# A change to a kernel

A Trainium2 kernel in raw Bass. Each change is traced through the code before it is run; then its result is given, and at the end why.

## The inputs

From the reference program:

~~~python
D_MODEL = 1024
BATCH = 1
SEQ = 1024
DEPTH = 1
DEC_BATCH = 1
DEC_SEQ = 256
PAST_LEN = 128
F32 = jnp.float32
HEAD_DIM = 64
MIX_WIDTH = D_MODEL
N_HEADS_A = MIX_WIDTH // (2 * HEAD_DIM)
WIDTH_A = N_HEADS_A * HEAD_DIM
N_HEADS_B = MIX_WIDTH // (2 * HEAD_DIM)
N_KV_B = N_HEADS_B // 4
WIDTH_B = N_HEADS_B * HEAD_DIM
KV_WIDTH_B = N_KV_B * HEAD_DIM
IN_COLS = 3 * WIDTH_A + WIDTH_B + 2 * KV_WIDTH_B
SPLITS = (WIDTH_A, 2 * WIDTH_A, 3 * WIDTH_A, 3 * WIDTH_A + WIDTH_B, 3 * WIDTH_A + WIDTH_B + KV_WIDTH_B)
DILATED_PATTERNS = ((128, 1), (512, 4), (2048, 16))
ROPE_THETA = 500000.0
ROPE_DIMS_A = HEAD_DIM // 4
AXIAL_THETA = 10000.0
GRID_W = 64
Q_BLOCK = 128
N_GROUPS = 4
EXPERTS_PER_GROUP = 8
N_EXPERTS = N_GROUPS * EXPERTS_PER_GROUP
TOP_K_IN_GROUP = 2
D_EXPERT = D_MODEL // 2
MOE_BLOCK = 128
EPS = 1e-6
NEG = -1e30
kernel_name = 'hybrid_dilated_axial_hmoe_encoder'
_drawn_inputs = setup_inputs
def setup_inputs(seed: int = 0) -> dict:
    key = jax.random.key(seed)
    ks = jax.random.split(key, 26)
    D = D_MODEL
    nrm = jax.random.normal
    return {
        'x_prompt': nrm(ks[0], (BATCH, SEQ, D), F32),
        'x_sample': nrm(ks[1], (DEC_BATCH, DEC_SEQ, D), F32),
        'c_prompt': nrm(ks[2], (BATCH, D), F32),
        'c_sample': nrm(ks[3], (DEC_BATCH, D), F32),
        'ln1_g': 1.0 + 0.05 * nrm(ks[4], (DEPTH, D), F32),
        'ln2_g': 1.0 + 0.05 * nrm(ks[5], (DEPTH, D), F32),
        'w_ada': 0.5 * D ** -0.5 * nrm(ks[6], (DEPTH, D, 6 * D), F32),
        'b_ada': 0.02 * nrm(ks[7], (DEPTH, 6 * D), F32),
        'w_in': D ** -0.5 * nrm(ks[8], (DEPTH, D, IN_COLS), F32),
        'w_out': MIX_WIDTH ** -0.5 * nrm(ks[9], (DEPTH, MIX_WIDTH, D), F32),
        'qn_g': 1.0 + 0.05 * nrm(ks[10], (DEPTH, HEAD_DIM), F32),
        'kn_g': 1.0 + 0.05 * nrm(ks[11], (DEPTH, HEAD_DIM), F32),
        'on_a_g': 1.0 + 0.05 * nrm(ks[12], (DEPTH, WIDTH_A), F32),
        'on_b_g': 1.0 + 0.05 * nrm(ks[13], (DEPTH, WIDTH_B), F32),
        'w_rg': D ** -0.5 * nrm(ks[14], (DEPTH, D, N_GROUPS), F32),
        'b_rg': 0.01 * nrm(ks[15], (DEPTH, N_GROUPS), F32),
        'w_re': D ** -0.5 * nrm(ks[16], (DEPTH, D, N_EXPERTS), F32),
        'b_re': 0.01 * nrm(ks[17], (DEPTH, N_EXPERTS), F32),
        'w1': D ** -0.5 * nrm(ks[18], (DEPTH, N_EXPERTS, D, D_EXPERT), F32),
        'w3': D ** -0.5 * nrm(ks[19], (DEPTH, N_EXPERTS, D, D_EXPERT), F32),
        'w2': D_EXPERT ** -0.5 * nrm(ks[20], (DEPTH, N_EXPERTS, D_EXPERT, D), F32),
        'lnf_g': 1.0 + 0.05 * nrm(ks[21], (D,), F32),
        'w_adaf': 0.5 * D ** -0.5 * nrm(ks[22], (D, 2 * D), F32),
        'b_adaf': 0.02 * nrm(ks[23], (2 * D,), F32),
    }
def setup_inputs(seed=0):
    import zlib
    import numpy as np
    out = dict(_drawn_inputs(seed))
    spreads = {}
    factors = {'ln1_g': 4.974,
     'ln2_g': 3.299,
     'qn_g': 8.0,
     'kn_g': 8.0,
     'on_a_g': 4.43,
     'on_b_g': 4.625,
     'b_rg': 37.895,
     'b_re': 8.0}
    for name, (base, spread) in spreads.items():
        noise = np.random.default_rng([zlib.crc32(name.encode()), seed]).standard_normal(out[name].shape)
        drawn = base * np.exp(spread * noise) if base else spread * noise
        out[name] = jnp.asarray(drawn.astype(out[name].dtype))
    for name, factor in factors.items():
        out[name] = (out[name] * factor).astype(out[name].dtype)
    return out
~~~

## The kernel

This version passes the check below. Parts that the changes do not touch are left out, as marked.

~~~python
from contextlib import ExitStack
import numpy as np
import concourse.bass as bass
from concourse import mybir
F32 = mybir.dt.float32
F32R = mybir.dt.float32r
BF16 = mybir.dt.bfloat16
I32 = mybir.dt.int32
ALU = mybir.AluOpType
ACT = mybir.ActivationFunctionType
AX = mybir.AxisListType
P = 128
D = 1024
KC = D // P
S0, S1 = 1024, 256
T = S0 + S1
NT = T // P
NT0 = S0 // P
HD = 64
NHA = NHB = 8
NKVB = 2
NKH = NHA + NKVB
WA = NHA * HD
IN_COLS = 3 * WA + WA + 2 * NKVB * HD
EPS = 1e-6
NG, EPG, NE, FE = 4, 8, 32, 512
HALF = 512
SCALE = HD ** -0.5
VW = HD + 1
BW = HD + 2
VA = NHA * VW
WIN = 256
NOV = (2 * T) // P - 1
NBLK = NE + NOV
NRAW, NEXTRA = 12, 8
BLOCKS = [(0, 512), (512, 1024), (1024, 1536), (1536, 2048), (2048, 2304)]
class Steps:
    def __init__(self, eng, sem):
        self.eng, self.sem, self.base, self.n = eng, sem, 0, 0
# ... lines 40 to 44 left out
    def enter(self, i, per):
        self.kept, self.per = self.base + self.n, per
        self.base, self.n = i * per + self.kept, 0
    def leave(self, times):
        assert self.n == self.per, (self.n, self.per)
        self.base, self.n = self.kept + times * self.per, 0
class Memory:
    def __init__(self, nc, ctx, prefix):
        self.nc, self.ctx, self.prefix, self.owned = nc, ctx, prefix, []
        ctx.callback(self.release)
# ... lines 55 to 58 left out
    def sb(self, name, shape, dt=F32):
        return self.ctx.enter_context(self.nc.sbuf_tensor(f"{self.prefix}_{name}", shape, dt))
    def ps(self, name, shape=(P, 512), dt=F32):
        return self.ctx.enter_context(self.nc.psum_tensor(f"{self.prefix}_{name}", list(shape), dt))
    def sem(self, name):
        self.owned.append(self.nc.alloc_semaphore(f"{self.prefix}_{name}"))
        return self.owned[-1]
    def sems(self, name, n):
        return [self.sem(f"{name}{i}") for i in range(n)]
def make_identity(nc, eng, ident, sem):
    eng.memset(ident[:], 0.0).then_inc(sem, 1)
# ... lines 70 to 148 stand in the diff
                act.copy(w_hi[:, k, half * WHALF:(half + 1) * WHALF], wraw[:, n % NW, :]).then_inc(hi_ready, 1)
# ... lines 150 to 250 stand in the diff
                    sp.wait_ge(h_ready, t + 1)
# ... lines 252 to 271 stand in the diff
            for n in range(4):
                sp.wait_ge(stored[n], 16 * (NT + 1))
            sp.wait_ge(stored[4], 32 * (NT + 1))
        @block.gpsimd
        def _(pool):
            pool.memset(neghalf[:], -0.5)
            pool.memset(eps[:], EPS)
            pool.memset(values[:], 1.0)
            make_identity(nc, pool, ident, const_made)
            def rstd_of(t, b):
                pool.wait_ge(ss_ready, t + 1)
# ... lines 283 to 290 stand in the diff
                    w = (8, NKVB)[j]
                    pool.wait_ge(reduced, 2 * t + j + 1)
                    pool.tensor_tensor(ms8[:, 0:w], ss8[:, 0:w], eps[:, 0:w], ALU.add).then_inc(ms8_ready, 1)
# ... lines 294 to 299 stand in the diff
                act.wait_ge(x_loaded[b], (u + 1) * 16)
                if not isinstance(t, int) or t:
                    act.wait_ge(tp_ready, t)
                act.activation(h[:], x[:, b, :], ACT.Square, scale=D ** -0.5, accum_out=ss[:, b:b + 1]).then_inc(ss_ready, 1)
            def split_hi(t, b):
                act.wait_ge(tp_ready, t + 1)
                act.copy(hT_hi[:, b].rearrange("p k t -> p (k t)")[:, 0:HALF], tp[:, 0:HALF])
                act.copy(hT_hi[:, b].rearrange("p k t -> p (k t)")[:, HALF:D], tp[:, HALF:D]).then_inc(hi_ready, 1)
            square(0, 0, 0)
            split_hi(0, 0)
            def body(t, b, u, s_next, last):
                if not last:
                    square(t + 1, 1 - b, u + b)
                for n in order(last):
                    lo, hi = BLOCKS[n]
                    act.wait_ge(proj_ready[n], t + 1)
                    act.wait_ge(stored[n], (t + 1) * (16 if n < 4 else 32))
# ... lines 317 to 323 stand in the diff
                        act.activation(sq[:, 0:w], pp[n][:, 0:w], ACT.Square, scale=HD ** -0.5).then_inc(squared[n], 1)
                    if n == 2 and not last:
                        split_hi(t + 1, 1 - b)
            for n in range(5):
                act.sem_inc(stored[n], 16 if n < 4 else 32)
            act.sem_inc(staged[4], 1)
            tiles(act, body)
        @block.vector
        def _(dve):
            own = Steps(dve, dve_own)
            def make_h(t, b, u, s):
                dve.wait_ge(rstd_ready, t + 1)
                dve.wait_ge(mods_loaded, 64 + 32 * s)
                dve.scalar_tensor_tensor(out=h[:], in0=x[:, b, :], scalar=rstd[:, b:b + 1], in1=a1[:], op0=ALU.mult,
                                         op1=ALU.mult).then_inc(h_mul, 1)
                dve.wait_ge(h_mul, t + 1)
                dve.tensor_tensor(h[:], h[:], sh1[:], ALU.add).then_inc(h_ready, 1)
            def split_lo(t, b):
                dve.wait_ge(hi_ready, t + 1)
# ... lines 343 to 349 stand in the diff
                dve.wait_ge(copied[n], t + 2)
                dve.wait_ge(staged[(4, 0)[n]], t + 1 + int(last and n == 0))
                dve.wait_ge(rope_loaded[b], (u + 1) * 16)
                dve.tensor_tensor(a, v[:, :, 0:16], cos, ALU.mult)
                dve.tensor_tensor(c[:, :, 0:8], v[:, :, 8:16], sin[:, :, 0:8], ALU.mult)
                own.did(dve.tensor_tensor(c[:, :, 8:16], v[:, :, 0:8], sin[:, :, 8:16], ALU.mult))
                own.wait()
                dve.tensor_tensor(v[:, :, 0:16], a, c, ALU.add).then_inc(staged[n], 1)
            def norm_b(t, b, u, n, last):
# ... lines 359 to 365 stand in the diff
                dve.wait_ge(rs8_ready, 2 * t + j + 1)
                dve.wait_ge(staged[3 if j else 4 if last else 1], t + 1)
                own.did(dve.tensor_tensor(v3, v3, rs8[:, 0:H].unsqueeze(2).to_broadcast([P, H, HD]), ALU.mult))
                own.wait()
                own.did(dve.tensor_tensor(v3, v3, gqk[:, j, :].unsqueeze(1).to_broadcast([P, H, HD]), ALU.mult))
                own.wait()
                cos = rope[:, b, 32:96].unsqueeze(1).to_broadcast([P, H, HD])
                sin = rope[:, b, 96:160].rearrange("p (a c d) -> p a c d", a=2, c=2)
                v5 = v.rearrange("p (h a c d) -> p h a c d", a=2, c=2, d=16)
                s5 = sq[:, 0:W].rearrange("p (h a c d) -> p h a c d", a=2, c=2, d=16)
                dve.tensor_tensor(t1[:, 0:W].rearrange("p (h d) -> p h d", d=HD), v3, cos, ALU.mult)
                for c in range(2):
                    step = dve.tensor_tensor(s5[:, :, :, c, :], v5[:, :, :, 1 - c, :],
                                             sin[:, :, c, :].unsqueeze(1).to_broadcast([P, H, 2, 16]), ALU.mult)
# ... lines 380 to 396 stand in the diff
                pe.wait_ge(h_ready, t + 1)
                if not isinstance(t, int) or t:
                    pe.wait_ge(hT_ready, t)
# ... lines 400 to 405 stand in the diff
                pe.sem_inc(bank_read[n], 1)
            def body(t, b, u, s_next, last):
                pe.wait_ge(hT_ready, t + 1)
                for n in order(last):
                    lo, hi = BLOCKS[n]
                    pe.wait_ge(bank_read[n], t + 1)
                    for k in range(KC):
                        for a, w in ((hT_hi, w_hi), (hT_hi, w_lo), (hT_lo, w_hi)):
                            mm = pe.matmul(pp[n][:, 0:hi - lo], a[:, b, k, :], w[:, k, lo:hi],
                                           start=(k == 0 and w is w_hi and a is hT_hi),
                                           stop=(k == KC - 1 and a is hT_lo))
# ... lines 417 to 422 stand in the diff
    HP, STEPS = NHA // 2, NT0 + 1
    LAST = NHA * STEPS
    PAD = 64
    KW = PAD + S0 + PAD + S1
    SAMPLE = PAD + S0 + PAD
    NGR = STEPS
    with ExitStack() as ctx:
# ... lines 430 to 449 left out
        q_loaded, k_loaded, stored = m.sems("q_loaded", HP), m.sems("k_loaded", HP), m.sems("stored", 2)
# ... lines 451 to 460 left out
        def _(sp):
            def load_heads(hp):
                cols = slice(hp * P, (hp + 1) * P)
# ... lines 464 to 503 left out
        def _(pool):
# ... lines 505 to 508 left out
            for h in range(NHA):
                cols = slice(h * HD, (h + 1) * HD)
# ... lines 511 to 530 left out
        def _(act):
            def split_hi(h):
                cols = slice(h * HD, (h + 1) * HD)
# ... lines 534 to 568 left out
            def keep_turned_b(i):
# ... lines 570 to 575 left out
                dst = kT_b if what == "k" else kL_b
# ... lines 577 to 661 left out
        def _(pe):
# ... lines 663 to 692 left out
            def scores(n):
# ... lines 694 to 699 left out
                for x in range(2):
                    if i == NT0:
                        rows, keys = slice(S0 + x * P, S0 + (x + 1) * P), slice(SAMPLE, SAMPLE + WIN)
                    elif x == 0:
                        rows, keys = slice(i * P, (i + 1) * P), slice(i * P, i * P + WIN)
                    else:
                        g, c = divmod(i, 4)
                        rows, keys = slice(g * 512 + c, (g + 1) * 512, 4), slice(PAD + c, PAD + S0, 4)
# ... lines 708 to 718 left out
            def values(n):
# ... lines 720 to 757 left out
def stage_grouped(nc, kT, kL, v2, parts0, qT0, ident_f, ident, fold, q_dram, branches, o_dram):
    near_dram, far_dram = branches
    G = NHB // NKVB
    UNITS = [(t, kv) for t in range(NT) for kv in range(NKVB)]
    STEPS = [(u, hh) for u, (t, _) in enumerate(UNITS) for hh in (range(G) if t < NT0 else (None,))]
    LAST, NU = len(STEPS), len(UNITS)
# ... lines 764 to 767 left out
    with ExitStack() as ctx:
# ... lines 769 to 788 left out
        tp_ready, hi_kept, lo_kept = m.sems("tp_ready", 2), m.sems("hi_kept", 2), m.sems("lo_kept", 2)
        q_loaded, stored, joined, parts_loaded = (m.sems("q_loaded", 2), m.sems("stored", 2), m.sems("joined", 2),
                                                  m.sems("parts_loaded", 2))
# ... lines 792 to 1107 left out
        w_hi, w_lo = m.sb("w_hi", [P, KC, D], F32R), m.sb("w_lo", [P, KC, D], F32R)
        wraw, o, x = ring[:, 0:KC, :], ring[:, KC:KC + 2, :], ring[:, KC + 2:KC + 4, :]
# ... lines 1110 to 1117 left out
        ident = m.sb("ident", [P, P])
# ... lines 1119 to 1128 left out
        raw_loaded, o_loaded, x_loaded = m.sems("raw_loaded", KC), m.sems("o_loaded", 2), m.sems("x_loaded", 2)
        yp_ready = m.sems("yp_ready", 2)
        block = ctx.enter_context(nc.Block())
        LOOPS = 3
        def tiles(eng, body):
            body(0, 0, 0, 0)
            with eng.Fori(0, LOOPS) as i:
                body(2 * i + 1, 1, i, 0)
                body(2 * i + 2, 0, i + 1, 0)
            for t in range(2 * LOOPS + 1, NT):
                body(t, t % 2, t // 2, int(t >= NT0))
# ... lines 1140 to 1146 left out
            def load_mods(s):
                for dst, v in ((g1, 2), (sh2, 3), (a2, 4)):
                    sp.dma_start(dst[:], mods[s, v, :].unsqueeze(0).to_broadcast([P, D])).then_inc(mods_loaded, 16)
# ... lines 1150 to 1161 left out
            def body(t, b, u, s):
                if not isinstance(t, int) or t + 2 < NT:
                    sp.wait_ge(x1_ready, t + 1)
                    sp.sem_inc(carried, 1)
                    load(t + 2, b)
                sp.wait_ge(h2_ready, t + 1)
                sp.dma_start(h2_dram[bass.ts(t, P), :], h2[:]).then_inc(h2_stored, 16)
                if isinstance(t, int) and t == NT0 - 1:
                    load_mods(1)
# ... lines 1171 to 1185 left out
            def body(t, b, u, s):
                pool.wait_ge(ss_ready, t + 1)
                pool.tensor_tensor(ms[:], ss[:], eps[:], ALU.add).then_inc(ms_ready, 1)
                pool.wait_ge(ms_ready, t + 1)
                pool.tensor_tensor(rstd[:], ms[:], neghalf[:], ALU.pow).then_inc(rstd_ready, 1)
# ... lines 1191 to 1209 left out
            def body(t, b, u, s):
                if not is_last(t):
                    split_hi(t + 1, 1 - b)
                if not isinstance(t, int) or t:
                    keep_h2T(t - 1)
                act.wait_ge(x1_ready, t + 1)
                act.sem_inc(carried, 1)
                act.activation(sq[:], x1[:, bass.ts(t, D)], ACT.Square, scale=D ** -0.5, accum_out=ss[:]).then_inc(ss_ready, 1)
# ... lines 1218 to 1226 left out
            def split_lo(t, b):
                dve.wait_ge(oT_hi_ready, t + 1)
                dve.tensor_tensor(oT_lo[:, b].rearrange("p k t -> p (k t)"), tp[:],
                                  oT_hi[:, b].rearrange("p k t -> p (k t)").bitcast(F32), ALU.subtract).then_inc(oT_ready, 1)
# ... lines 1231 to 1305 left out
def stage_route(nc, extra, extra_loaded, w2, w3, logits, gates, slots, tokens, overflow):
    NCH, CONSTS = 2, 12
# ... lines 1308 to 1328 left out
        before = m.sb("before", [P, NT + 1, NE], BF16)
# ... lines 1330 to 1334 left out
        slot = m.sb("slot", [P, NCH, NT])
        pp = m.ps("pp", (P, (NT + 1) * NE))
        tp = m.ps("tp")
        own_sem, consts, subbed, exped, d_ready, e_ready, sel_ready, pos_ready, places_ready, tokens_ready = (
            m.sem(n) for n in ("own", "consts", "subbed", "exped", "d_ready", "e_ready", "sel_ready", "pos_ready",
                               "places_ready", "tokens_ready"))
# ... lines 1341 to 1474 left out
def stage_experts(nc, raw, raw_loaded, extra, extra_loaded, tokens, h2_dram, w1, w3, w2, y_dram):
    FC = FE // P
    CH, NSPL = D, 6
    with ExitStack() as ctx:
        m = Memory(nc, ctx, "exp")
        w_hi, w_lo = m.sb("w_hi", [P, NSPL, CH], F32R), m.sb("w_lo", [P, NSPL, CH], F32R)
        rows = m.sb("rows", [P, 2], I32)
# ... lines 1482 to 1486 left out
        ident = m.sb("ident", [P, P])
        pa, pb, thp = m.ps("pa"), m.ps("pb"), m.ps("thp")
        py, txp = m.ps("py", (P, D)), m.ps("txp", (P, D))
# ... lines 1490 to 1493 left out
        x_loaded = m.sems("x_loaded", 2)
        block = ctx.enter_context(nc.Block())
        LOOPS = (NE - 6) // 2
        def experts(eng, body, tail=None):
# ... lines 1498 to 1563 left out
            def body(e, b, turn):
                if more(e, 2):
                    pool.wait_ge(tx_ready, e + 1)
                    pool.sem_inc(carried, 1)
                    gather(e + 2, b)
# ... lines 1569 to 1622 left out
        def _(dve):
            def split_lo(e, c):
                to, _ = place(e, c, NSPL)
                dve.wait_ge(hi_done, number(e, c) + 1)
                dve.tensor_tensor(w_lo[:, to, :], raw_at(e, c)[0], w_hi[:, to, :].bitcast(F32), ALU.subtract).then_inc(lo_done, 1)
# ... lines 1628 to 1642 left out
            def body(e, b, turn):
                for c in chunks(e):
                    split_lo(e, c)
                    if first(e) and c == 3:
                        split_xT(0, 0)
                    if c == 2 and not first(e):
                        gate_up(e - 1)
                    if c == 5:
                        split_hT(e - 1)
                    if c == 8 and more(e, 1):
                        split_xT(e + 1, 1 - b)
# ... lines 1654 to 1720 left out
def stage_overflow(nc, tokens, overflow, h2_dram, w1, w3, w2, y_dram):
    FC = FE // P
    with ExitStack() as ctx:
        m = Memory(nc, ctx, "ovf")
        w1_sb, w3_sb, w2_sb = m.sb("w1", [P, KC, FE]), m.sb("w3", [P, KC, FE]), m.sb("w2", [P, FC, D])
        rows = m.sb("rows", [P, 1], I32)
        xg, xT = m.sb("xg", [P, D]), m.sb("xT", [P, KC, P])
        u, hm, hT, y = m.sb("u", [P, FE]), m.sb("hm", [P, FE]), m.sb("hT", [P, FC, P]), m.sb("y", [P, D])
        ident = m.sb("ident", [P, P])
        pa, pb, thp = m.ps("pa"), m.ps("pb"), m.ps("thp")
        py, txp = m.ps("py", (P, D)), m.ps("txp", (P, D))
# ... lines 1732 to 1745 left out
            def body(j):
                sp.wait_ge(y_stored, 16 * (j + 1))
                sp.sem_inc(carried, 1)
                e = sp.value_load(overflow[0:1, bass.ds(j, 1)], min_val=0, max_val=NE - 1)
                for dst, w, k in ((w1_sb, w1, KC), (w3_sb, w3, KC), (w2_sb, w2, FC)):
                    sp.dma_start(dst[:].rearrange("p k n -> p (k n)"),
                                 w[bass.ds(e, 1)].rearrange("e (p k) n -> (e p) (k n)", k=k)).then_inc(w_loaded, 16)
                sp.wait_ge(y_kept, j + 1)
                sp.sem_inc(carried, 1)
                sp.dma_start(y_dram[bass.ts(NE + j, P), :], y[:]).then_inc(y_stored, 16)
                sp.wait_ge(y_stored, 16 * (j + 2))
                sp.sem_inc(carried, 1)
# ... lines 1758 to 1761 left out
            def body(j):
                pool.wait_ge(y_stored, 16 * (j + 1))
                pool.sem_inc(carried, 1)
                pool.tensor_copy(rows[:], tokens[:, bass.ds(NE + j, 1)]).then_inc(rows_ready, 1)
                pool.wait_ge(rows_ready, j + 1)
                pool.sem_inc(carried, 1)
                pool.indirect_dma_start(xg[:], None, h2_dram, bass.IndirectOffsetOnAxis(ap=rows[:], axis=0)
                                        ).then_inc(x_loaded, 16)
# ... lines 1770 to 1772 left out
            def body(j):
                act.wait_ge(ab_ready, 2 * j + 1)
                act.activation(u[:], pa[:], ACT.Silu).then_inc(silued, 1)
                act.wait_ge(y_ready, j + 1)
                act.copy(y[:], py[:]).then_inc(y_kept, 1)
# ... lines 1778 to 1780 left out
            def body(j):
                dve.wait_ge(tx_ready, j + 1)
                dve.tensor_copy(xT[:].rearrange("p k t -> p (k t)"), txp[:]).then_inc(xT_ready, 1)
                dve.wait_ge(ab_ready, 2 * j + 2)
                dve.wait_ge(silued, j + 1)
                dve.tensor_tensor(hm[:], u[:], pb[:], ALU.mult).then_inc(hm_ready, 1)
                dve.wait_ge(th_ready, j + 1)
                dve.tensor_copy(hT[:].rearrange("p k t -> p (k t)"), thp[:]).then_inc(hT_ready, 1)
# ... lines 1789 to 1814 left out
def stage_combine(nc, gates, slots, x1, y_dram, mods, out):
    NY, NM, AHEAD = 3, 3, 4
    with ExitStack() as ctx:
# ... lines 1818 to 1822 left out
        rows = m.sb("rows", [P, NT, 2], I32)
        ident, gate = m.sb("ident", [P, P]), m.sb("gate", [P, NT, 2, P])
        mix = [m.ps(f"mix{i}", (P, D)) for i in range(NM)]
        names = ("eps_made", "id_made", "rows_ready", "gate_ready", "mixed", "gated", "x2_ready", "ms_ready", "rstd_ready", "scaled", "res_ready")
        (eps_made, id_made, rows_ready, gate_ready, mixed, gated, x2_ready, ms_ready, rstd_ready, scaled, res_ready) = (m.sem(n) for n in names)
        y_loaded = m.sems("y_loaded", NT)
        stored, g2_loaded, last_loaded = m.sems("stored", 2), m.sems("g2_loaded", 2), m.sems("last_loaded", 2)
# ... lines 1830 to 1833 left out
        def _(sp):
            def load_mods(s, which):
                for dst, v in which:
                    sp.dma_start(dst[:, s, :], mods[s, v, :].unsqueeze(0).to_broadcast([P, D])).then_inc(
                        (g2_loaded if dst is g2 else last_loaded)[s], 16)
# ... lines 1839 to 1925 left out
def hybrid_encoder_kernel(nc, x_all, c_all, ln1_g, ln2_g, w_ada, b_ada, w_in, w_out, qn_g, kn_g, on_a_g, on_b_g,
                          w_rg, b_rg, w_re, b_re, w1, w3, w2, lnf_g, w_adaf, b_adaf, rope_tab, count_tab, out):
    def scratch(name, shape):
        return nc.dram_tensor(name, shape, F32, kind="Internal").ap()
    mods = scratch("mods", (2, 8, D))
    q, k, v = scratch("q", (T, WA + NHB * HD)), scratch("k", (T, NKH * HD)), scratch("v", (T, VA + NKVB * HD))
    branches = scratch("near", (T, NHA, BW)), scratch("far", (S0, NHA, BW))
    o, h2 = scratch("o", (T, D)), scratch("h2", (T, D))
    y = scratch("y", (NBLK * P, D))
# ... lines 1935 to 1942 stand in the diff
        partsB, qTB = m.sb("parts", [P, NHB, 2, HD], F32R), m.sb("qT", [P, NHB // NKVB, P], F32R)
        ident_f, ident, fold = m.sb("ident_f", [P, P]), m.sb("ident", [P, P], F32R), m.sb("fold", [P, HD])
        stage_dilated(nc, kT, kL, v2, partsB, qTB, ident_f, ident, fold, q, k, v, count_tab, branches, y)
        stage_grouped(nc, kT, kL, v2, partsB, qTB, ident_f, ident, fold, q, branches, o)
    with ExitStack() as ctx:
        m = Memory(nc, ctx, "route")
# ... lines 1949 to 1952 left out
        with ExitStack() as ring_ctx:
            ring = Memory(nc, ring_ctx, "ring")
            raw, raw_loaded = ring.sb("raw", [P, NRAW, D]), ring.sems("raw_loaded", NRAW)
# ... lines 1956 to 1976 left out
def count_table():
# ... lines 1978 to 1980 left out
    key, row = np.arange(WIN)[None, :], np.arange(P)[:, None]
# ... lines 1982 to 2009 left out
~~~

## The check

Each version is built for the chip and then run in the instruction-level simulator with its race detector on. The run must end, and the outputs must be finite and agree with the reference within bounds. A version can fail by a data race, a semaphore race, a deadlock, NaN or inf, wrong values, a read of memory that it has not written, or a refusal by the build. The simulator fills memory that was never written with NaN and refuses most reads of bytes that still belong to an earlier tile. The race detector takes semaphore waits and drains, with what follows from them, as order. Queue order serves between TensorE's matmuls and transposes, except in the row-tile case below; on another engine it does not order a compute instruction's write after an earlier compute instruction's read, whatever the distance. It also counts as data races, when nothing orders them, two engines on one PSUM bank and 32-partition quadrant, reads included; two matmuls from different row tiles of one tiling mode into one bank and quadrant; and two Pool instructions in which different Q7 cores both read or both write the same 16 partitions, the cores being counted from each operand's start partition. A wait on an engine's compute instruction covers its earlier compute instructions. Most reads of SBUF or PSUM bytes last written under another tensor's name are refused, padding included.

## Change 1, to the kernel above

~~~diff
--- before.py
+++ after.py
@@ -70,79 +70,64 @@
     eng.wait_ge(sem, 1)
     eng.affine_select(out=ident[:], in_=ident[:], compare_op=ALU.not_equal, fill=1.0, base=0,
                       pattern=[[-1, P]], channel_multiplier=1).then_inc(sem, 1)
-def stage_modulation(nc, w_hi, w_lo, c_all, w_ada, b_ada, w_adaf, b_adaf, ln1_g, ln2_g, lnf_g, w_in, mods):
-    NR, NW = 6, 2
+def stage_modulation(nc, w_hi, w_lo, cT, first, x_all, c_all, w_ada, b_ada, ln1_g, w_in, rope_tab, qn_g, kn_g, mods):
+    NR, NW = 3, 3
     WHALF = IN_COLS // 2
-    NC, NWC = 8 * KC, 2 * KC
-    vectors = [(w_ada, b_ada, v * D, {1: ln1_g, 4: ln2_g}.get(v)) for v in range(6)] + [
-        (w_adaf, b_adaf, 0, None), (w_adaf, b_adaf, D, lnf_g)]
-    scales = [v for v in range(8) if vectors[v][3] is not None]
+    NV, NC, NWC = 2, 2 * KC, 2 * KC
     with ExitStack() as ctx:
         m = Memory(nc, ctx, "mod")
         ring = m.sb("ring", [P, NR, D])
         wraw = m.sb("wraw", [P, NW, WHALF])
         c_sb = m.sb("c", [2, D])
-        cT = m.sb("cT", [P, KC, 2])
         ident = m.sb("ident", [2, 2])
-        bias, norm_w, row = m.sb("bias", [2, 2, D]), m.sb("norm_w", [2, D]), m.sb("row", [2, 2, D])
+        norm_w, row = m.sb("norm_w", [2, D]), m.sb("row", [2, NV, D])
         pc = m.ps("pc")
         pm = [m.ps(f"pm{i}", [2, D]) for i in range(2)]
         names = ("c_loaded", "silued", "id_made", "cT_ready", "cT_copied", "ring_used", "hi_ready", "lo_ready", "row_ready",
-                 "scaled", "norm_w_loaded")
+                 "scaled", "norm_w_loaded", "row_stored", "pad_made")
         (c_loaded, silued, id_made, cT_ready, cT_copied, ring_used, hi_ready, lo_ready, row_ready,
-         scaled, norm_w_loaded) = (m.sem(n) for n in names)
+         scaled, norm_w_loaded, row_stored, pad_made) = (m.sem(n) for n in names)
         ring_loaded, raw_loaded = m.sems("ring_loaded", NR), m.sems("raw_loaded", NW)
-        bias_loaded, row_stored = m.sems("bias_loaded", 2), m.sems("row_stored", 2)
+        bias_loaded = m.sems("bias_loaded", 2)
         block = ctx.enter_context(nc.Block())
         @block.sync
         def _(sp):
             sp.dma_start(c_sb[:], c_all).then_inc(c_loaded, 16)
-            def load_w_in(n):
+            for n in range(NC):
+                v, k = divmod(n, KC)
+                if n >= NR:
+                    sp.wait_ge(ring_used, n - NR + 1)
+                sp.dma_start(ring[:, n % NR, :], w_ada.rearrange("(p k) n -> p k n", k=KC)[:, k, v * D:(v + 1) * D]
+                             ).then_inc(ring_loaded[n % NR], 16)
+            for n in range(NWC):
                 k, half = divmod(n, 2)
                 if n >= NW:
                     sp.wait_ge(lo_ready, n - NW + 1)
                 sp.dma_start(wraw[:, n % NW, :], w_in.rearrange("(p k) n -> p k n", k=KC)[:, k, half * WHALF:(half + 1) * WHALF]
                              ).then_inc(raw_loaded[n % NW], 16)
-            for n in range(NC):
-                v, k = divmod(n, KC)
-                w, _, col, _ = vectors[v]
-                if n >= NR:
-                    sp.wait_ge(ring_used, n - NR + 1)
-                sp.dma_start(ring[:, n % NR, :], w.rearrange("(p k) n -> p k n", k=KC)[:, k, col:col + D]
-                             ).then_inc(ring_loaded[n % NR], 16)
-                if n % (NC // NWC) == 0:
-                    load_w_in(n // (NC // NWC))
+                if n == NW:
+                    first.load_tiles(sp, x_all, rope_tab, qn_g, kn_g)
+                if n == NWC - 3:
+                    sp.wait_ge(row_stored, 32)
+                    first.load_mods(sp, mods, 0)
         @block.gpsimd
         def _(pool):
-            def load_bias(v):
-                _, b, col, norm = vectors[v]
-                if v >= 2:
-                    pool.wait_ge(row_ready, v - 1)
-                pool.dma_start(bias[:, v % 2, :], b[col:col + D].unsqueeze(0).to_broadcast([2, D])).then_inc(bias_loaded[v % 2], 16)
-                if norm is not None:
-                    if scales.index(v):
-                        pool.wait_ge(scaled, scales.index(v))
-                    pool.dma_start(norm_w[:], norm[:].unsqueeze(0).to_broadcast([2, D])).then_inc(norm_w_loaded, 16)
-            load_bias(0)
-            load_bias(1)
+            for v in range(NV):
+                pool.dma_start(row[:, v, :], b_ada[v * D:(v + 1) * D].unsqueeze(0).to_broadcast([2, D])).then_inc(bias_loaded[v], 16)
+            pool.dma_start(norm_w[:], ln1_g[:].unsqueeze(0).to_broadcast([2, D])).then_inc(norm_w_loaded, 16)
             pool.memset(ident[:], 0.0).then_inc(id_made, 1)
             pool.wait_ge(id_made, 1)
             pool.affine_select(out=ident[:], in_=ident[:], compare_op=ALU.not_equal, fill=1.0, base=0,
                                pattern=[[-1, 2]], channel_multiplier=1).then_inc(id_made, 1)
-            for v in range(8):
-                if v in scales:
-                    pool.wait_ge(scaled, scales.index(v) + 1)
-                else:
-                    pool.wait_ge(row_ready, v + 1)
-                pool.dma_start(mods[:, v, :], row[:, v % 2, :]).then_inc(row_stored[v % 2], 16)
-                if v + 2 < 8:
-                    load_bias(v + 2)
-            for b in range(2):
-                pool.wait_ge(row_stored[b], 16 * 4)
+            pool.wait_ge(row_ready, 1)
+            pool.dma_start(mods[:, 0, :], row[:, 0, :]).then_inc(row_stored, 16)
+            pool.wait_ge(scaled, 1)
+            pool.dma_start(mods[:, 1, :], row[:, 1, :]).then_inc(row_stored, 16)
+            pool.wait_ge(row_stored, 32)
         @block.scalar
         def _(act):
             act.wait_ge(c_loaded, 16)
-            act.activation(row[:, 0, :], c_sb[:], ACT.Silu).then_inc(silued, 1)
+            act.activation(c_sb[:], c_sb[:], ACT.Silu).then_inc(silued, 1)
             for n in range(NWC):
                 k, half = divmod(n, 2)
                 act.wait_ge(raw_loaded[n % NW], 16 * (n // NW + 1))
@@ -150,101 +135,110 @@
         @block.vector
         def _(dve):
             dve.wait_ge(cT_ready, 1)
-            dve.tensor_copy(cT[:].rearrange("p k s -> p (k s)"), pc[:, 0:2 * KC]).then_inc(cT_copied, 1)
-            def split_lo(n):
+            dve.tensor_copy(cT[:, :, 0:2], pc[:, 0:2 * KC].rearrange("p (k s) -> p k s", s=2)).then_inc(cT_copied, 1)
+            for v in range(NV):
+                dve.wait_ge(ring_used, (v + 1) * KC)
+                dve.wait_ge(bias_loaded[v], 16)
+                dve.tensor_tensor(row[:, v, :], row[:, v, :], pm[v][:], ALU.add).then_inc(row_ready, 1)
+            dve.wait_ge(row_ready, 2)
+            dve.wait_ge(norm_w_loaded, 16)
+            dve.scalar_tensor_tensor(out=row[:, 1, :], in0=row[:, 1, :], scalar=1.0, in1=norm_w[:], op0=ALU.add, op1=ALU.mult
+                                     ).then_inc(scaled, 1)
+            for n in range(NWC):
                 k, half = divmod(n, 2)
                 cols = slice(half * WHALF, (half + 1) * WHALF)
                 dve.wait_ge(hi_ready, n + 1)
-                dve.tensor_tensor(w_lo[:, k, cols], wraw[:, n % NW, :], w_hi[:, k, cols].bitcast(F32),
-                                  ALU.subtract).then_inc(lo_ready, 1)
-            for v in range(8):
-                for n in range(v * NWC // 8, (v + 1) * NWC // 8):
-                    split_lo(n)
-                dve.wait_ge(ring_used, (v + 1) * KC)
-                dve.wait_ge(bias_loaded[v % 2], 16 * (v // 2 + 1))
-                if v >= 2:
-                    dve.wait_ge(row_stored[v % 2], 16 * (v // 2))
-                dve.tensor_tensor(row[:, v % 2, :], pm[v % 2][:], bias[:, v % 2, :], ALU.add).then_inc(row_ready, 1)
-                if v in scales:
-                    dve.wait_ge(row_ready, v + 1)
-                    dve.wait_ge(norm_w_loaded, 16 * (scales.index(v) + 1))
-                    dve.scalar_tensor_tensor(out=row[:, v % 2, :], in0=row[:, v % 2, :], scalar=1.0, in1=norm_w[:], op0=ALU.add,
-                                             op1=ALU.mult).then_inc(scaled, 1)
+                dve.tensor_tensor(w_lo[:, k, cols], wraw[:, n % NW, :], w_hi[:, k, cols].bitcast(F32), ALU.subtract).then_inc(lo_ready, 1)
         @block.tensor
         def _(pe):
             pe.wait_ge(silued, 1)
             pe.wait_ge(id_made, 2)
             for k in range(KC):
-                mm = pe.transpose(pc[:, 2 * k:2 * k + 2], row[:, 0, k:D:KC], ident[:])
+                mm = pe.transpose(pc[:, 2 * k:2 * k + 2], c_sb[:, k:D:KC], ident[:])
             mm.then_inc(cT_ready, 1)
             pe.wait_ge(cT_copied, 1)
             for n in range(NC):
                 v, k = divmod(n, KC)
                 pe.wait_ge(ring_loaded[n % NR], 16 * (n // NR + 1))
-                if v >= 2 and k == 0:
-                    pe.wait_ge(row_ready, v - 1)
                 for j in range(D // HALF):
-                    mm = pe.matmul(pm[v % 2][:, j * HALF:(j + 1) * HALF], cT[:, k, :], ring[:, n % NR, j * HALF:(j + 1) * HALF],
+                    mm = pe.matmul(pm[v][:, j * HALF:(j + 1) * HALF], cT[:, k, 0:2], ring[:, n % NR, j * HALF:(j + 1) * HALF],
                                    start=(k == 0), stop=(k == KC - 1))
                 mm.then_inc(ring_used, 1)
-def stage_projection(nc, w_hi, w_lo, x_all, mods, rope_tab, qn_g, kn_g, q_dram, k_dram, v_dram):
+class First:
+    def __init__(self, m):
+        self.x, self.rope = m.sb("x", [P, 2, D]), m.sb("rope", [P, 2, 160])
+        self.a1, self.sh1, self.gqk = m.sb("a1", [P, D]), m.sb("sh1", [P, D]), m.sb("gqk", [P, 2, HD])
+        self.x_loaded, self.rope_loaded = m.sems("x_loaded", 2), m.sems("rope_loaded", 2)
+        self.mods_loaded = m.sem("mods_loaded")
+    def load_tiles(self, sp, x_all, rope_tab, qn_g, kn_g):
+        for t in range(2):
+            sp.dma_start(self.x[:, t, :], x_all[t * P:(t + 1) * P, :]).then_inc(self.x_loaded[t], 16)
+            sp.dma_start(self.rope[:, t, :], rope_tab[t * P:(t + 1) * P, :]).then_inc(self.rope_loaded[t], 16)
+        sp.dma_start(self.gqk[:, 0, :], qn_g[:].unsqueeze(0).to_broadcast([P, HD])).then_inc(self.mods_loaded, 16)
+        sp.dma_start(self.gqk[:, 1, :], kn_g[:].unsqueeze(0).to_broadcast([P, HD])).then_inc(self.mods_loaded, 16)
+    def load_mods(self, sp, mods, s):
+        sp.dma_start(self.sh1[:], mods[s, 0, :].unsqueeze(0).to_broadcast([P, D])).then_inc(self.mods_loaded, 16)
+        sp.dma_start(self.a1[:], mods[s, 1, :].unsqueeze(0).to_broadcast([P, D])).then_inc(self.mods_loaded, 16)
+def stage_projection(nc, w_hi, w_lo, cT, first, x_all, mods, rope_tab, w_ada, b_ada, w_adaf, b_adaf, ln2_g, lnf_g, q_dram, k_dram, v_dram):
+    CW, KS, NR = 256, 4, 2
     with ExitStack() as ctx:
         m = Memory(nc, ctx, "prj")
-        x = m.sb("x", [P, 2, D])
-        rope = m.sb("rope", [P, 2, 160])
+        x, rope, a1, sh1, gqk = first.x, first.rope, first.a1, first.sh1, first.gqk
+        x_loaded, rope_loaded, mods_loaded = first.x_loaded, first.rope_loaded, first.mods_loaded
         h = m.sb("h", [P, D])
         hT_hi, hT_lo = m.sb("hT_hi", [P, 2, KC, P], F32R), m.sb("hT_lo", [P, 2, KC, P], F32R)
-        stage = m.sb("stage", [P, IN_COLS])
+        stage = m.sb("stage", [P, IN_COLS - WA])
         values = m.sb("values", [P, NHA, VW])
-        a1, sh1 = m.sb("a1", [P, D]), m.sb("sh1", [P, D])
         sq, t1 = m.sb("sq", [P, 512]), m.sb("t1", [P, 512])
         t1b = m.sb("t1b", [P, 128])
-        gqk = m.sb("gqk", [P, 2, HD])
         ident = m.sb("ident", [P, P])
         ss, ms, rstd = m.sb("ss", [P, 2]), m.sb("ms", [P, 2]), m.sb("rstd", [P, 2])
         ss8, ms8, rs8 = m.sb("ss8", [P, 8]), m.sb("ms8", [P, 8]), m.sb("rs8", [P, 8])
         neghalf, eps = m.sb("neghalf", [P, 8]), m.sb("eps", [P, 8])
         tp = m.ps("tp", (P, D))
         pp = [m.ps(f"pp{n}") for n in range(5)]
-        names = ("const_made", "mods_loaded", "ss_ready", "ms_ready", "rstd_ready", "h_mul", "h_ready", "tp_ready",
+        names = ("const_made", "ss_ready", "ms_ready", "rstd_ready", "h_mul", "h_ready", "tp_ready",
                  "hi_ready", "hT_ready", "reduced", "ms8_ready", "rs8_ready", "dve_own")
-        (const_made, mods_loaded, ss_ready, ms_ready, rstd_ready, h_mul, h_ready, tp_ready, hi_ready, hT_ready, reduced,
+        (const_made, ss_ready, ms_ready, rstd_ready, h_mul, h_ready, tp_ready, hi_ready, hT_ready, reduced,
          ms8_ready, rs8_ready, dve_own) = (m.sem(n) for n in names)
-        x_loaded, rope_loaded = m.sems("x_loaded", 2), m.sems("rope_loaded", 2)
         proj_ready, copied, squared = m.sems("proj_ready", 5), m.sems("copied", 5), m.sems("squared", 5)
         staged, stored = m.sems("staged", 5), m.sems("stored", 5)
         block = ctx.enter_context(nc.Block())
         bank_read = copied[:3] + squared[3:]
-        LOOPS, LAST = 3, NT - 1
-        def tiles(eng, body, steps=None, per=None):
-            with eng.Fori(0, LOOPS) as i:
-                if steps:
-                    steps.enter(i, per)
-                for b in range(2):
-                    body(2 * i + b, b, i, 0, False)
-                if steps:
-                    steps.leave(LOOPS)
-            for t in range(2 * LOOPS, NT):
+        LAST = NT - 1
+        PLACE = (slice(0, 512), slice(512, 1024), None, slice(1024, 1536), slice(1536, 1792))
+        vectors = [(w_ada, b_ada, v * D, {4: ln2_g}.get(v)) for v in range(2, 6)] + [(w_adaf, b_adaf, 0, None), (w_adaf, b_adaf, D, lnf_g)]
+        PARTS = [(v, part) for v in range(len(vectors)) for part in range(D // CW)]
+        SCALED = [i for i, (v, _) in enumerate(PARTS) if vectors[v][3] is not None]
+        NSLOT = len(PARTS) * KC // KS
+        ring = m.sb("ring", [P, NR, KS, CW])
+        row, norm_w = m.sb("row", [2, 2, CW]), m.sb("norm_w", [2, CW])
+        pm = m.ps("pm", (P, HALF))
+        ring_loaded, bias_loaded = m.sems("ring_loaded", NR), m.sems("bias_loaded", 2)
+        ring_used, row_ready, scaled, norm_w_loaded, row_stored = (
+            m.sem(n) for n in ("ring_used", "row_ready", "scaled", "norm_w_loaded", "row_stored"))
+        def tiles(eng, body):
+            for t in range(NT):
                 body(t, t % 2, t // 2, int(t + 1 >= NT0), t == LAST)
         def order(last):
             return (3, 4, 0, 1, 2) if last else (0, 1, 2, 3, 4)
-        stores = [(q_dram, 0, 0, 512), (k_dram, 0, 512, 1024), (v_dram, 0, 0, VA), (q_dram, 512, 1536, 2048)]
+        stores = [(q_dram, 0, WA), (k_dram, 0, WA), (v_dram, 0, VA), (q_dram, WA, WA)]
         @block.sync
         def _(sp):
             def load_x(t, b):
                 sp.dma_start(x[:, b, :], x_all[bass.ts(t, P), :]).then_inc(x_loaded[b], 16)
             def load_rope(t, b):
                 sp.dma_start(rope[:, b, :], rope_tab[bass.ts(t, P), :]).then_inc(rope_loaded[b], 16)
-            def load_mods(s):
-                sp.dma_start(sh1[:], mods[s, 0, :].unsqueeze(0).to_broadcast([P, D])).then_inc(mods_loaded, 16)
-                sp.dma_start(a1[:], mods[s, 1, :].unsqueeze(0).to_broadcast([P, D])).then_inc(mods_loaded, 16)
-            load_x(0, 0)
-            load_mods(0)
-            sp.dma_start(gqk[:, 0, :], qn_g[:].unsqueeze(0).to_broadcast([P, HD])).then_inc(mods_loaded, 16)
-            sp.dma_start(gqk[:, 1, :], kn_g[:].unsqueeze(0).to_broadcast([P, HD])).then_inc(mods_loaded, 16)
-            load_rope(0, 0)
-            load_x(1, 1)
-            load_rope(1, 1)
+            def load_ring(i):
+                part, c = divmod(i, KC // KS)
+                v, col = PARTS[part]
+                w, _, c0, _ = vectors[v]
+                if i >= NR:
+                    sp.wait_ge(ring_used, i - NR + 1)
+                sp.dma_start(ring[:, i % NR], w.rearrange("(p k) n -> p k n", k=KC)[:, c * KS:(c + 1) * KS, c0 + col * CW:c0 + (col + 1) * CW]
+                             ).then_inc(ring_loaded[i % NR], 16)
+            for i in range(NR):
+                load_ring(i)
             def body(t, b, u, s_next, last):
                 peeled = isinstance(t, int)
                 if not peeled or t + 2 < NT:
@@ -252,20 +246,23 @@
                     load_x(t + 2, b)
                 if peeled and t == NT0 - 2:
                     sp.wait_ge(h_ready, NT0)
-                    load_mods(1)
+                    first.load_mods(sp, mods, 1)
                 for n in order(last):
+                    slot = 5 * t + order(last).index(n) + NR
+                    if slot < NSLOT:
+                        load_ring(slot)
                     if n == 4:
                         sp.wait_ge(staged[4], t + 2)
-                        sp.dma_start(k_dram[bass.ts(t, P), WA:WA + 128], stage[:, 2048:2176]).then_inc(stored[4], 16)
-                        sp.dma_start(v_dram[bass.ts(t, P), VA:VA + 128], stage[:, 2176:2304]).then_inc(stored[4], 16)
+                        sp.dma_start(k_dram[bass.ts(t, P), WA:WA + 128], stage[:, 1536:1664]).then_inc(stored[4], 16)
+                        sp.dma_start(v_dram[bass.ts(t, P), VA:VA + 128], stage[:, 1664:1792]).then_inc(stored[4], 16)
                         continue
-                    dst, c, lo, hi = stores[n]
+                    dst, c, w = stores[n]
                     if n == 2:
                         sp.wait_ge(copied[n], t + 2)
                     else:
                         sp.wait_ge(staged[n], t + 1)
-                    rows = values[:].rearrange("p h d -> p (h d)") if n == 2 else stage[:, lo:hi]
-                    sp.dma_start(dst[bass.ts(t, P), c:c + hi - lo], rows).then_inc(stored[n], 16)
+                    rows = values[:].rearrange("p h d -> p (h d)") if n == 2 else stage[:, PLACE[n]]
+                    sp.dma_start(dst[bass.ts(t, P), c:c + w], rows).then_inc(stored[n], 16)
                 if not peeled or t + 2 < NT:
                     load_rope(t + 2, b)
             tiles(sp, body)
@@ -283,8 +280,35 @@
                 pool.tensor_tensor(ms[:, b:b + 1], ss[:, b:b + 1], eps[:, 0:1], ALU.add).then_inc(ms_ready, 1)
                 pool.wait_ge(ms_ready, t + 1)
                 pool.tensor_tensor(rstd[:, b:b + 1], ms[:, b:b + 1], neghalf[:, 0:1], ALU.pow).then_inc(rstd_ready, 1)
+            def load_bias(i):
+                v, part = PARTS[i]
+                _, b, c0, norm = vectors[v]
+                cols = slice(c0 + part * CW, c0 + (part + 1) * CW)
+                if i >= 2:
+                    pool.wait_ge(row_stored, 16 * (i - 1))
+                pool.dma_start(row[:, i % 2, :], b[cols].unsqueeze(0).to_broadcast([2, CW])).then_inc(bias_loaded[i % 2], 16)
+                if i in SCALED:
+                    if SCALED.index(i):
+                        pool.wait_ge(scaled, SCALED.index(i))
+                    pool.dma_start(norm_w[:], norm[part * CW:(part + 1) * CW].unsqueeze(0).to_broadcast([2, CW])).then_inc(norm_w_loaded, 16)
+            def store_row(i):
+                v, part = PARTS[i]
+                if i in SCALED:
+                    pool.wait_ge(scaled, SCALED.index(i) + 1)
+                else:
+                    pool.wait_ge(row_ready, i + 1)
+                pool.dma_start(mods[:, 2 + v, part * CW:(part + 1) * CW], row[:, i % 2, :]).then_inc(row_stored, 16)
             rstd_of(0, 0)
+            load_bias(0)
+            load_bias(1)
+            def row_slots(t):
+                return range(5 * t * KS // KC, 5 * (t + 1) * KS // KC)
             def body(t, b, u, s_next, last):
+                for i in row_slots(t):
+                    if i >= 1 and i <= len(PARTS):
+                        store_row(i - 1)
+                    if i >= 1 and i + 1 < len(PARTS):
+                        load_bias(i + 1)
                 if not last:
                     rstd_of(t + 1, 1 - b)
                 for j in range(2):
@@ -294,6 +318,8 @@
                     pool.wait_ge(ms8_ready, 2 * t + j + 1)
                     pool.tensor_tensor(rs8[:, 0:w], ms8[:, 0:w], neghalf[:, 0:w], ALU.pow).then_inc(rs8_ready, 1)
             tiles(pool, body)
+            assert row_slots(LAST)[-1] == len(PARTS)
+            pool.wait_ge(row_stored, 16 * len(PARTS))
         @block.scalar
         def _(act):
             def square(t, b, u):
@@ -317,7 +343,7 @@
                     if n == 2:
                         act.copy(values[:, :, 0:HD], pp[n][:].rearrange("p (h d) -> p h d", d=HD)).then_inc(copied[n], 1)
                     else:
-                        act.copy(stage[:, lo:hi], pp[n][:, 0:hi - lo]).then_inc(copied[n], 1)
+                        act.copy(stage[:, PLACE[n]], pp[n][:, 0:hi - lo]).then_inc(copied[n], 1)
                     if n >= 3:
                         w = (512, 128)[n - 3]
                         act.wait_ge(staged[7 - n], t + 1)
@@ -343,7 +369,7 @@
                 dve.tensor_tensor(hT_lo[:, b].rearrange("p k t -> p (k t)"), tp[:],
                                   hT_hi[:, b].rearrange("p k t -> p (k t)").bitcast(F32), ALU.subtract).then_inc(hT_ready, 1)
             def rope_a(t, b, u, n, last):
-                v = stage[:, BLOCKS[n][0]:BLOCKS[n][1]].rearrange("p (h d) -> p h d", d=HD)
+                v = stage[:, PLACE[n]].rearrange("p (h d) -> p h d", d=HD)
                 a, c = (z[:, 0:128].rearrange("p (h d) -> p h d", d=16) for z in (t1, t1b))
                 cos = rope[:, b, 0:16].unsqueeze(1).to_broadcast([P, 8, 16])
                 sin = rope[:, b, 16:32].unsqueeze(1).to_broadcast([P, 8, 16])
@@ -359,7 +385,7 @@
                 j = n - 3
                 H = (8, NKVB)[j]
                 W = H * HD
-                v = stage[:, BLOCKS[n][0]:BLOCKS[n][0] + W]
+                v = stage[:, PLACE[n].start:PLACE[n].start + W]
                 v3 = v.rearrange("p (h d) -> p h d", d=HD)
                 dve.wait_ge(squared[n], t + 2)
                 dve.tensor_reduce(ss8[:, 0:H], sq[:, 0:W].rearrange("p (h d) -> p h d", d=HD), AX.X, ALU.add).then_inc(reduced, 1)
@@ -380,17 +406,29 @@
                 own.did(step)
                 own.wait()
                 dve.tensor_tensor(v, t1[:, 0:W], sq[:, 0:W], ALU.add).then_inc(staged[n], 1)
+            def take_row(i):
+                dve.wait_ge(ring_used, (i + 1) * KC // KS)
+                dve.wait_ge(bias_loaded[i % 2], 16 * (i // 2 + 1))
+                r = row[:, i % 2, :]
+                dve.tensor_tensor(r, r, pm[0:2, 0:CW], ALU.add).then_inc(row_ready, 1)
+                if i in SCALED:
+                    dve.wait_ge(row_ready, i + 1)
+                    dve.wait_ge(norm_w_loaded, 16 * (SCALED.index(i) + 1))
+                    dve.scalar_tensor_tensor(out=r, in0=r, scalar=1.0, in1=norm_w[:], op0=ALU.add, op1=ALU.mult).then_inc(scaled, 1)
             make_h(0, 0, 0, 0)
             split_lo(0, 0)
             def body(t, b, u, s_next, last):
                 if not last:
                     make_h(t + 1, 1 - b, u + b, s_next)
                 for n in order(last):
+                    slot = 5 * t + order(last).index(n)
+                    if slot and slot % (KC // KS) == 0 and slot <= NSLOT:
+                        take_row(slot * KS // KC - 1)
                     if n != 2:
                         (norm_b if n >= 3 else rope_a)(t, b, u, n, last)
                     elif not last:
                         split_lo(t + 1, 1 - b)
-            tiles(dve, body, own, 2 * 8)
+            tiles(dve, body)
         @block.tensor
         def _(pe):
             def transposes(t):
@@ -400,6 +438,16 @@
                 for k in range(KC):
                     mm = pe.transpose(tp[:, k * P:(k + 1) * P], h[:, k:D:KC], ident[:])
                 mm.then_inc(tp_ready, 1)
+            def modulate(i):
+                if i >= NSLOT:
+                    return
+                part, c = divmod(i, KC // KS)
+                pe.wait_ge(ring_loaded[i % NR], 16 * (i // NR + 1))
+                if part and c == 0:
+                    pe.wait_ge(row_ready, part)
+                for k in range(KS):
+                    mm = pe.matmul(pm[0:2, 0:CW], cT[:, c * KS + k, 0:2], ring[:, i % NR, k, :], start=(c + k == 0), stop=(c * KS + k == KC - 1))
+                mm.then_inc(ring_used, 1)
             pe.wait_ge(const_made, 2)
             transposes(0)
             for n in range(5):
@@ -417,6 +465,7 @@
                     mm.then_inc(proj_ready[n], 1)
                     if n == 2 and not last:
                         transposes(t + 1)
+                    modulate(5 * t + order(last).index(n))
             tiles(pe, body)
 def stage_dilated(nc, kT_b, kL_b, v2_b, parts_b, qT_b, ident_f, ident, fold, q_dram, k_dram, v_dram, count_tab, branches, y_dram):
     near_dram, far_dram = branches
@@ -1935,8 +1984,9 @@
     with ExitStack() as ctx:
         m = Memory(nc, ctx, "in")
         w_hi, w_lo = m.sb("w_hi", [P, KC, IN_COLS], F32R), m.sb("w_lo", [P, KC, IN_COLS], F32R)
-        stage_modulation(nc, w_hi, w_lo, c_all, w_ada, b_ada, w_adaf, b_adaf, ln1_g, ln2_g, lnf_g, w_in, mods)
-        stage_projection(nc, w_hi, w_lo, x_all, mods, rope_tab, qn_g, kn_g, q, k, v)
+        cT, first = m.sb("cT", [P, KC, 2]), First(m)
+        stage_modulation(nc, w_hi, w_lo, cT, first, x_all, c_all, w_ada, b_ada, ln1_g, w_in, rope_tab, qn_g, kn_g, mods)
+        stage_projection(nc, w_hi, w_lo, cT, first, x_all, mods, rope_tab, w_ada, b_ada, w_adaf, b_adaf, ln2_g, lnf_g, q, k, v)
     with ExitStack() as ctx:
         m = Memory(nc, ctx, "kv")
         kT, kL, v2 = m.sb("kT", [P, NKVB, T], F32R), m.sb("kL", [P, NKVB, T], F32R), m.sb("v2", [P, NT, NKVB, 2, HD], F32R)
~~~

### Trace

1. Hunks in order.
 - `stage_modulation`: only 2 vectors remain (NV=2, NC=16), with `ring` 3 slots and `wraw` 3 slots. `bias` is gone, the bias lands in `row`, Silu is done in place on `c_sb`, `cT` is passed in, and SP loads the first tiles and mods.
 - `First`: owns x, rope, a1, sh1, gqk and their semaphores.
 - `stage_projection` header: `stage` shrinks to 1792 columns, PLACE is added, plus `ring` [P,2,4,256], `row`, `norm_w`, the PSUM bank `pm` and new semaphores. `tiles` is fully unrolled.
 - SP: `load_ring` per slot, with store columns moved.
 - Pool: `load_bias`, `store_row` and `row_slots` in `body`.
 - ACT and DVE: PLACE; `take_row` on DVE.
 - PE: `modulate`.
 - Top level: `cT` and `First(m)`.

2. Space in modulation, bytes per partition. IN_COLS = 2304, so `w_hi` + `w_lo` = 2 × 73728 = 147456. cT takes 64. First takes 8192+1280+4096+4096+512 = 18176. Then ring 12288, wraw 13824, c 4096, ident 8 (32 padded), norm_w 4096, row 8192. The sum is 208224, while the Trainium skill's SBUF page leaves about 208 KiB = 212992 usable. It fits by about 4,600.

3. Space in projection.
 - Shared: 147456+64+18176 = 165696.
 - Existing: h 4096, hT 16384, stage 7168, values 2080, sq and t1 4096, t1b 512, ident 512, the ss/ms/rstd trio padded 96, the 8-wide trio 96, neghalf and eps 64. Running total 200800.
 - New: ring 8192, row 2048, norm_w 1024. Total 212064.
 It fits by about 800 bytes. PSUM: tp 2 + pp 5 + pm 1 = 8 banks, exactly full.

4. Modulation stage, ring. SP waits `ring_used, n - NR + 1`: for n=3 that is 1, so slot 0 has been read; for n=15 it is 13. PE waits `16 * (n // NR + 1)` on the slot's own semaphore. `wraw` for n=3 waits lo_ready 1, and lo n=0 follows hi n=0, so both readers are done. DVE runs its two vectors before any `split_lo`, needing ring_used 16, which does not depend on `w_in`. SP reaches `w_in` after ring_used 13. No cycle appears here.

5. Could the in-place bias race? `row[:, v, :]` is written by DMA, and DVE waits `bias_loaded[v]` at 16 before adding `pm[v]`, whose matmuls are covered by ring_used 8 and 16. The scale step waits row_ready 2. Pool stores row 0 on row_ready 1 and row 1 on scaled 1; DVE touches row 0 no more. SP's mods load waits row_stored 32, both stores complete. Ordered throughout. The transposes read `c_sb` after silued 1. `cT` is written whole by the copy `cT[:, :, 0:2]`.

6. First's loads may still be in flight at the end of the block. Their semaphores live in the outer Memory, and the consumers wait `x_loaded[b]`, `rope_loaded[b]` and `mods_loaded` 64 = four DMAs × 16. The second mods load follows h_ready 8 and is awaited at 96. These values agree.

7. PLACE. n=3 sits at 1024:1536 and n=4 at 1536:1792, width 256 = 2304−2048. K is stored from 1536:1664 and V from 1664:1792; `norm_b` for n=4 uses 1536:1664. All correct. `Steps` without `enter` keeps base 0 and counts straight on; its `did` and `wait` bodies are left out.

8. Constants of the deferred vectors. PARTS = 6 × 4 = 24, NSLOT = 24 × 8 / 4 = 48. There are 50 positions (t, n). SCALED = 8..11 and 20..23. SP at position s loads slot s+2 on ring_used s+1, i.e. after `modulate(s)`. PE at slot 2p waits row_ready p, given by `take_row(p-1)` at DVE position 2p. On counts alone these match.

9. Pool body. `row_slots(t)` = range(20t//8, 20(t+1)//8): t=0 gives 0,1; t=1 gives 2,3,4; t=9 gives 22,23,24, so the assertion holds. The body's order on the Pool queue is first `for i in row_slots(t)` with `store_row(i - 1)`, and only then `rstd_of(t + 1, 1 - b)`. Question: does `store_row` wait on something DVE does only after it has that rstd?

10. Pool, by hand. `rstd_of(0, 0)` leaves rstd_ready = 1, and `load_bias(0)` and `load_bias(1)` issue. Body t=0: i=0 does nothing. i=1 calls `store_row(0)`; 0 is not in SCALED, hence `pool.wait_ge(row_ready, i + 1)` with i=0, a wait for row_ready ≥ 1. `rstd_of(1, 1)` stands behind that wait.

11. DVE, by hand. `make_h(0, 0, 0, 0)` waits rstd_ready 1 and passes; `split_lo(0, 0)` passes. Body t=0 begins with `if not last: make_h(t + 1, ...)`, i.e. `make_h(1, 1, 0, 0)`, whose first line is `dve.wait_ge(rstd_ready, t + 1)` = 2. The second increment of rstd_ready comes only from `rstd_of(1, 1)`. `take_row(0)` comes later in this body, at slot 2 (n=2): `slot and slot % (KC // KS) == 0`.

12. Is there another source? row_ready of this stage is incremented only in `take_row`; rstd_ready only in `rstd_of`. The first stage has its own `row_ready`, a separate allocation under prefix "mod". The release lines are left out, but every stage's counts presume a start at zero. So Pool waits for row_ready 1 from DVE, and DVE waits for rstd_ready 2 from Pool. Both queues stop in the first tile, on any timing.

13. Remaining engines. PE can do `modulate(0)` and `modulate(1)`, then stops: `transposes(1)` waits h_ready 2 after n=2, and h_ready stays at 1. ACT and SP starve behind them. The Pool j-loop on `reduced` is never reached. The later pairing would close on its own terms: in t=1, i=4 needs slot 8, which precedes `norm_b` for n=3.

14. Weighing. Space fits, though tightly; operands are legal (DVE adds SBUF to one PSUM input, and Pool does not touch PSUM). No earlier fault was found in modulation. The cycle of steps 10 and 11 is certain on every schedule and is met in tile 0 of the projection. The forecast is a deadlock.

Verdict before the run: it deadlocks (chance of passing: 3 in 100).

### Result

The version deadlocked.

~~~text
DeadlockException: Deadlock detected!
simulate(): machine quiescent with 7 timeline(s) still parked — deadlock:
  Core 0: DVE waits for PL, PL waits for DVE.
  The program has branches, so an instruction said to be still to come may never run.
  Core 0: DVE is stuck at I-1052 (EventSemaphore, just before kernel.py:363): prj_rstd_ready (Sem108) is 1 and must be >= 2. PL I-568 (TensorTensor, kernel.py:282) would add 1, but comes 3 instructions after I-562, where PL is stuck; 8 more instructions would add to it.
  Core 0: PL is stuck at I-562 (DMACopy, kernel.py:300): prj_row_ready (Sem148) is 0 and must be >= 1. DVE I-1074 (TensorTensor, kernel.py:413) would add 1, but comes 14 instructions after I-1052, where DVE is stuck; 23 more instructions would add to it.
  Core 0: PE is stuck at I-1734 (EventSemaphore, just before kernel.py:439): prj_h_ready (Sem110) is 1 and must be >= 2. DVE I-1055 (TensorTensor, kernel.py:366) would add 1, but comes 2 instructions after I-1052, where DVE is stuck; 8 more instructions would add to it.
  Core 0: SP is stuck at I-316 (DMACopy, kernel.py:265): prj_staged0 (Sem133) is 0 and must be >= 1. DVE I-1063 (TensorTensor, kernel.py:383) would add 1, but comes 7 instructions after I-1052, where DVE is stuck; 9 more instructions would add to it.
  Core 0: ACT is stuck at I-811 (TensorCopy, kernel.py:332): prj_tp_ready (Sem111) is 1 and must be >= 2. PE I-1742 (Matmult, kernel.py:439) would add 1, but comes 8 instructions after I-1734, where PE is stuck; 8 more instructions would add to it.
~~~

## Trying a fix

Steps 10 and 11 hold: Pool's I-562 awaits prj_row_ready 1, DVE's I-1052 prj_rstd_ready 2. Moving rstd_of alone leaves norm_w cycles (load_bias(10) awaits tile 4) and store_row(22) behind tile 9's norm_b. Pool needs DVE's slot order, norm_w loaded one row later.

~~~diff
--- before.py
+++ after.py
@@ -288,4 +288,7 @@
                     pool.wait_ge(row_stored, 16 * (i - 1))
                 pool.dma_start(row[:, i % 2, :], b[cols].unsqueeze(0).to_broadcast([2, CW])).then_inc(bias_loaded[i % 2], 16)
+            def load_norm(i):
+                v, part = PARTS[i]
+                norm = vectors[v][3]
                 if i in SCALED:
                     if SCALED.index(i):
@@ -302,15 +305,18 @@
             load_bias(0)
             load_bias(1)
-            def row_slots(t):
-                return range(5 * t * KS // KC, 5 * (t + 1) * KS // KC)
             def body(t, b, u, s_next, last):
-                for i in row_slots(t):
-                    if i >= 1 and i <= len(PARTS):
-                        store_row(i - 1)
-                    if i >= 1 and i + 1 < len(PARTS):
-                        load_bias(i + 1)
                 if not last:
                     rstd_of(t + 1, 1 - b)
-                for j in range(2):
+                for n in order(last):
+                    i, rest = divmod(5 * t + order(last).index(n), KC // KS)
+                    if i and not rest:
+                        store_row(i - 1)
+                        if i + 1 < len(PARTS):
+                            load_bias(i + 1)
+                        if i < len(PARTS):
+                            load_norm(i)
+                    if n < 3:
+                        continue
+                    j = n - 3
                     w = (8, NKVB)[j]
                     pool.wait_ge(reduced, 2 * t + j + 1)
@@ -319,5 +325,5 @@
                     pool.tensor_tensor(rs8[:, 0:w], ms8[:, 0:w], neghalf[:, 0:w], ALU.pow).then_inc(rs8_ready, 1)
             tiles(pool, body)
-            assert row_slots(LAST)[-1] == len(PARTS)
+            assert (5 * NT - 1) * KS // KC == len(PARTS)
             pool.wait_ge(row_stored, 16 * len(PARTS))
         @block.scalar
~~~

Pool now gives rstd first. At slot 2i its row work awaits only take_row(i-1), which DVE runs before norm_b of that slot, in the last tile's order too. The norm_w load for row i reaches take_row(i) at slot 2i+2. Counts stay at 24 stores and 8 norm loads, and no space is added. The remaining risk is a race or a fault in an omitted line that the early stop hid. Chance of passing: 84 in 100.

The patched version passed the check.

The pass confirms the whole patch; neither `load_norm` nor the slot order was tested alone, and it was not run on a chip. It cures the fault and keeps the deferred rows. Given up is lead for `norm_w`: its load moves from `i - 1` to `i`. "awaits only take_row(i-1)" is false: `pool.wait_ge(row_stored, 16 * (i - 1))` also holds it for `store_row(i-1)`. The rewritten assertion no longer inspects the loop.

## Why change 1 failed

The deciding rule is in the code's waits: each engine runs its stream in order, so a wait also holds back every later increment on its queue. Before the change, Pool's projection body began with `rstd_of` and held no row work; the rows were made in the modulation stage.

The same rule gives the later cycles that the early stop hid: work ahead of Pool's j-loop may not wait for a DVE step that follows a `norm_b` of that tile.

The Trainium skill's overview gives each engine its own stream, synchronised only through semaphores, so a chip would hang too (not run).

The trace in hindsight. The forecast of a deadlock was right. Steps 9 to 12 decided it, and the stops of PE, SP and ACT agree with step 13.

Recounted: 208224 and 212064 bytes, 24 parts, 48 slots and the ranges of `row_slots`. These counts are right. One sentence of step 13 is false: it says that the later pairing would close, but it looks only at i=4 of t=1 and the j-loop. In t=1, `store_row(2)` waits for slot 6, which stands behind `make_h(2, ...)`, and `rstd_of(2, 0)` stands behind that store, so the same kind of cycle would recur.

Nor does moving `rstd_of` first suffice. At i=9 in tile 3, `load_bias(10)` waits for two `scaled` increments. The second comes from `take_row(9)` at slot 20, in tile 4, while Pool's j-loop for tile 3 stands behind the wait. In tile 9 the order is (3, 4, 0, 1, 2): `norm_b` for n=3 precedes slot 46, for which `store_row(22)` waits. These two were counted from the code; no run showed them alone. The patched version follows DVE's slot order and loads `norm_w` after `take_row(i-1)`.

Steps 7 and 12 noted left-out lines, the `Steps` methods and the release; the message's `prj_` names settle that the semaphores belong to this stage. The build accepted the tight space, since the simulator ran.

To carry over. When side work with a semaphore wait is placed ahead of an engine's existing instructions in a loop body, trace for every iteration, the peeled or reordered last one included, whether the awaited engine first needs, directly or through another engine, one of the instructions now standing behind that wait.
